# A change to a kernel

A Trainium2 kernel in raw Bass. Each change is traced through the code before it is run; then its result is given, and at the end why.

## The inputs

From the reference program:

~~~python
D_MODEL = 1024
BATCH = 1
SEQ = 256
DEPTH = 2
N_META = 16
N_MIXERS = 2
D_FF = 2816
CONV_WIDTH = 3
GLA_HEADS = 4
GLA_DK = D_MODEL // 2
GLA_DV = D_MODEL
GLA_HEAD_K = GLA_DK // GLA_HEADS
GLA_HEAD_V = GLA_DV // GLA_HEADS
GLA_GATE_RANK = 16
GLA_GATE_NORMALIZER = 16.0
GLA_CHUNK = 64
DEEPNORM_ALPHA = (2.0 * DEPTH) ** 0.25
DEEPNORM_BETA = (8.0 * DEPTH) ** -0.25
LN_EPS = 1e-5
RMS_EPS = 1e-6
N_CONV_LAYERS = (DEPTH + 1) // 2
N_GLA_LAYERS = DEPTH // 2
kernel_name = "hybrid_shortconv_gla_macaron_deepnorm"
_drawn_inputs = setup_inputs
def setup_inputs(seed: int = 0) -> dict:
    key = jax.random.key(seed)
    ks = jax.random.split(key, 16)
    nrm = jax.random.normal
    D, F = D_MODEL, D_FF
    gla_in_width = 2 * GLA_DK + 2 * GLA_DV + GLA_GATE_RANK
    return {
        "x": nrm(ks[0], (BATCH, SEQ, D), jnp.float32),
        "meta_tokens": nrm(ks[1], (N_META, D), jnp.float32),
        "ln_gain": 1.0 + 0.02 * nrm(ks[2], (DEPTH, 3, D), jnp.float32),
        "ln_bias": 0.02 * nrm(ks[3], (DEPTH, 3, D), jnp.float32),
        "ffn_w_in": nrm(ks[4], (DEPTH, 2, D, 2 * F), jnp.float32) * D ** -0.5,
        "ffn_w_out": nrm(ks[5], (DEPTH, 2, F, D), jnp.float32) * (F ** -0.5 * DEEPNORM_BETA),
        "conv_w_in": nrm(ks[6], (N_CONV_LAYERS, D, 3 * D), jnp.float32) * D ** -0.5,
        "conv_w": nrm(ks[7], (N_CONV_LAYERS, CONV_WIDTH, D), jnp.float32) * CONV_WIDTH ** -0.5,
        "conv_w_out": nrm(ks[8], (N_CONV_LAYERS, D, D), jnp.float32) * (D ** -0.5 * DEEPNORM_BETA),
        "gla_w_in": nrm(ks[9], (N_GLA_LAYERS, D, gla_in_width), jnp.float32) * D ** -0.5,
        "gla_w_gate_up": nrm(ks[10], (N_GLA_LAYERS, GLA_GATE_RANK, GLA_DK), jnp.float32) * GLA_GATE_RANK ** -0.5,
        "gla_b_gate": 0.01 * nrm(ks[11], (N_GLA_LAYERS, GLA_DK), jnp.float32),
        "gla_norm_w": 1.0 + 0.02 * nrm(ks[12], (N_GLA_LAYERS, GLA_HEAD_V), jnp.float32),
        "gla_w_out": nrm(ks[13], (N_GLA_LAYERS, GLA_DV, D), jnp.float32) * (GLA_DV ** -0.5 * DEEPNORM_BETA),
    }
def setup_inputs(seed=0):
    import zlib
    import numpy as np
    out = dict(_drawn_inputs(seed))
    spreads = {}
    factors = {'gla_b_gate': 8.0, 'gla_norm_w': 8.0}
    for name, (base, spread) in spreads.items():
        noise = np.random.default_rng([zlib.crc32(name.encode()), seed]).standard_normal(out[name].shape)
        drawn = base * np.exp(spread * noise) if base else spread * noise
        out[name] = __import__('jax').numpy.asarray(drawn.astype(out[name].dtype))
    for name, factor in factors.items():
        out[name] = (out[name] * factor).astype(out[name].dtype)
    return out
~~~

## The kernel

This version passes the check below. Parts that the changes do not touch are left out, as marked.

~~~python
from contextlib import ExitStack
import concourse.bass as bass
from concourse import mybir
F32 = mybir.dt.float32
F32R = mybir.dt.float32r
ALU = mybir.AluOpType
ACT = mybir.ActivationFunctionType
P = 128
LN_EPS = 1e-5
RMS_EPS = 1e-6
RAW = 4
RING = 8
KU = 8
FOLD = 4
def hybrid_trunk(nc, x, meta_tokens, ln_gain, ln_bias, ffn_w_in, ffn_w_out, conv_w_in, conv_w,
                 conv_w_out, gla_w_in, gla_w_gate_up, gla_b_gate, gla_norm_w, gla_w_out, out):
    _, SEQ, D = x.shape
    META = meta_tokens.shape[0]
    DEPTH = ln_gain.shape[0]
    F = ffn_w_out.shape[2]
    TAPS = conv_w.shape[1]
    RANK, DK = gla_w_gate_up.shape[1:]
    T = META + SEQ
    KD = D // P
    KF = F // P
    HEADS = DK // P
    VT = KD // HEADS
    HV = VT * P
    CH = 64
    NC = SEQ // CH
    BEFORE = NC * CH
    REST = T - BEFORE
    HALF = CH // 2
    LATE = T - P
    ALPHA = (2.0 * DEPTH) ** 0.25
    SETS = 3
    PAIRS = 4
    assert D == KU * P and META < CH // 2 and gla_norm_w.shape[1] == HV and DEPTH == 2
    FFN_IN, FFN_OUT = 2 * KF, 3 * KD
    K_PARTS = [(0, 8), (8, 16), (16, KF)]
    GLA_TILES = 1 + KD // 2 + KD // 2 + KD + KD
    unit0, at = {}, 0
    for name, count in [("f0", FFN_IN + FFN_OUT), ("conv", 4 * KD), ("f1", FFN_IN + FFN_OUT),
                        ("f2", FFN_IN + FFN_OUT), ("gla", GLA_TILES + KD), ("f3", FFN_IN + KF)]:
        unit0[name] = at
        at += count
    UNITS = at
    CONV_PARTS = (1, 2, 0)
    FFN_NORM = [0, 2, 3, 5]
    CONV_NORM, GLA_NORM = 1, 4
    LAST_NORM = 3 * DEPTH - 1
    OUT_UNIT = UNITS - KF
    TAIL = UNITS - RING
    TB = SEQ // P
    ctx = ExitStack()
    with ctx:
        def sb(name, shape, dt=F32):
            return ctx.enter_context(nc.sbuf_tensor(name, shape, dt))
        def sem(name):
            return ctx.enter_context(nc.semaphore(name))
        raw = sb("raw_weights", [P, RAW, KU * P])
# ... lines 62 to 68 stand in the diff
        z0_hi = sb("z0_hi", [P, T], F32R)
        minus128 = sb("minus128", [P, P], F32R)
        meanD = sb("meanD", [P, P])
        meanV = sb("meanV", [P, P])
        eps = sb("eps", [P, 2])
        table_warm = sb("table_warm", [P, 1])
        shift = sb("shift", [P, T])
        total = sb("total", [P, T])
        total_sq = sb("total_sq", [P, T])
        sq = sb("sq", [P, 2, T])
        mean = sb("mean", [P, T])
        mean_sq = sb("mean_sq", [P, T])
        var = std = mean_sq
        rstd = sb("rstd", [P, T])
        scaled = sb("scaled", [P, 3, T])
        silu_g = sb("silu_g", [P, SETS, T])
# ... lines 85 to 94 stand in the diff
            const_rows = first.enter_context(nc.sbuf_tensor("const_rows", [P, P], F32))
            count = first.enter_context(nc.sbuf_tensor("count", [P, 512], mybir.dt.int32))
            idle = first.enter_context(nc.sbuf_tensor("idle", [P, 512], mybir.dt.bfloat16))
        with ExitStack() as conv:
            cu = conv.enter_context(nc.sbuf_tensor("cu", [P, 2, TAPS - 1 + T], F32))
            u_sb = conv.enter_context(nc.sbuf_tensor("u_sb", [P, 2, T], F32))
            conv_t = conv.enter_context(nc.sbuf_tensor("conv_t", [P, 2, T], F32))
            yc_hi = conv.enter_context(nc.sbuf_tensor("yc_hi", [P, KD, T], F32R))
            yc_lo = conv.enter_context(nc.sbuf_tensor("yc_lo", [P, KD, T], F32R))
        gla = ctx.enter_context(ExitStack())
        def gb(name, shape, dt=F32):
            return gla.enter_context(nc.sbuf_tensor(name, shape, dt))
        y_hi = gb("y_hi", [P, KD, SEQ], F32R)
        y_lo = gb("y_lo", [P, KD, SEQ], F32R)
        kT = gb("kT", [P, HEADS, T])
        qT = gb("qT", [P, HEADS, SEQ])
        q_pos = gb("q_pos", [P, HEADS, SEQ])
        k_tiles = gb("k_tiles", [P, 2, NC // 2, 5, CH])
        q_late = sq[:, :, 0:LATE]
        gate_area = gb("gate_area", [P, 2, KD * SEQ])
        log_a = gate_area[:, 0, 0:HEADS * T].rearrange("p (h t) -> p h t", h=HEADS)
        soft = gate_area[:, 1, 0:HEADS * T].rearrange("p (h t) -> p h t", h=HEADS)
        o_sb = gate_area[:, 0, 0:KD * SEQ].rearrange("p (m t) -> p m t", m=KD)
        silu_out = gate_area[:, 1, 0:KD * SEQ].rearrange("p (m t) -> p m t", m=KD)
        b_sb = soft
        restart = shift
        d_ref = scaled
        d_last = gb("d_last", [P, 2, BEFORE])
        e_buf = silu_g
        e_last = gb("e_last", [P, BEFORE])
# ... lines 125 to 132 stand in the diff
            bias_row = last_stage.enter_context(nc.sbuf_tensor("bias_row", [P, D], F32))
            moments = last_stage.enter_context(nc.sbuf_tensor("moments", [P, TB, 2, 6], F32))
            mean_var = last_stage.enter_context(nc.sbuf_tensor("mean_var", [P, TB, 2], F32))
            tok_std = last_stage.enter_context(nc.sbuf_tensor("tok_std", [P, TB], F32))
            tok_rstd = last_stage.enter_context(nc.sbuf_tensor("tok_rstd", [P, TB], F32))
        v_tok = gb("v_tok", [P, 2, 3, HV])
        sT = gb("sT", [P, 2, 2, T])
        o_sq = gb("o_sq", [P, VT, SEQ])
# ... lines 141 to 146 stand in the diff
        raw_landed = [sem(f"raw_landed{i}") for i in range(RAW)]
        hi_split, lo_split, unit_used = sem("hi_split"), sem("lo_split"), sem("unit_used")
        rows_landed, gate_landed = sem("rows_landed"), sem("gate_landed")
        meta_landed, x_landed = sem("meta_landed"), [sem("x_landed0"), sem("x_landed1")]
        ident_zeroed, masks_set, fills_done = sem("ident_zeroed"), sem("masks_set"), sem("fills_done")
        consts_turned, consts_ready = sem("consts_turned"), sem("consts_ready")
        x_turned, first_resid = sem("x_turned"), sem("first_resid")
        idle_set, counted = sem("idle_set"), sem("counted")
        xhi_ready, xlo_ready, resid_ready = sem("xhi_ready"), sem("xlo_ready"), sem("resid_ready")
        zghi_ready, zglo_ready, fold_cols = sem("zghi_ready"), sem("zglo_ready"), sem("fold_cols")
        fold_step, fold_ready, alpha_bias_ready = sem("fold_step"), sem("fold_ready"), sem("alpha_bias_ready")
        silu_ready, prod_ready = sem("silu_ready"), sem("prod_ready")
        midhi_ready, mid_ready = sem("midhi_ready"), sem("mid_ready")
        z_ready, shift_meaned, shift_copied = sem("z_ready"), sem("shift_meaned"), sem("shift_copied")
        shifted, sq_ready, total_ready, totals_ready = sem("shifted"), sem("sq_ready"), sem("total_ready"), sem("totals_ready")
        stat_ready, mean_copied, meansq_ready = sem("stat_ready"), sem("mean_copied"), sem("meansq_ready")
        z_summed, sq_summed = sem("z_summed"), sem("sq_summed")
        mean_filled, z0_rounded = sem("mean_filled"), sem("z0_rounded")
        centred, var_ready, std_ready, rstd_ready = sem("centred"), sem("var_ready"), sem("std_ready"), sem("rstd_ready")
        scaled_ready, h_ready = sem("scaled_ready"), sem("h_ready")
        pad_zeroed, u_copied, conv_step, yc_ready = sem("pad_zeroed"), sem("u_copied"), sem("conv_step"), sem("yc_ready")
        gz_ones, gla_evac = sem("gz_ones"), sem("gla_evac")
        logits_made, logits_folded, soft_step, log_a_ready = sem("logits_made"), sem("logits_folded"), sem("soft_step"), sem("log_a_ready")
        alpha_applied, shift_off = sem("alpha_applied"), sem("shift_off")
        restart_set, scanned, diffs_ready = sem("restart_set"), sem("scanned"), sem("diffs_ready")
        exps_ready, kst_ready, decayed = sem("exps_ready"), sem("kst_ready"), sem("decayed")
        gate_zeroed = sem("gate_zeroed")
        late_step, late_ready, margin_set = sem("late_step"), sem("late_ready"), sem("margin_set")
        v_turned, v_tok_ready = sem("v_turned"), sem("v_tok_ready")
        scores_made, scores_copied, scores_masked = sem("scores_made"), sem("scores_copied"), sem("scores_masked")
        o_made, o_copied, o_squared, o_summed = sem("o_made"), sem("o_copied"), sem("o_squared"), sem("o_summed")
        ms_made, rms_root, rms_ready = sem("ms_made"), sem("rms_root"), sem("rms_ready")
        o_scaled = sem("o_scaled")
        y_step, last_step, yhi_ready, y_ready = sem("y_step"), sem("last_step"), sem("yhi_ready"), sem("y_ready")
        resid_turned, resid_copied, row_landed = sem("resid_turned"), sem("resid_copied"), sem("row_landed")
        last_made, z_added, moments_ready, moments_joined = sem("last_made"), sem("z_added"), sem("moments_ready"), sem("moments_joined")
        tok_std_ready, tok_rstd_ready, gained = sem("tok_std_ready"), sem("tok_rstd_ready"), sem("gained")
        out_ready, out_stored = sem("out_ready"), sem("out_stored")
        POOL_LOWS = 5
        Y_CHUNKS = {19: (0, 1), 20: (2,), 21: (3,), 22: (4,), 23: (5,), 24: (6, 7)}
        SPLITS = {9: (14,), 10: (15,), 11: (16,), 12: (17,), 13: (18, 19), 14: (20,), 15: (21, 22), 16: (23,), 17: (24, 25)}
        SPLITS.update({j: (j + RING,) for j in range(18, GLA_TILES - 1)})
        def ln_gain_col(q, k):
            return consts[:, q * KD + k:q * KD + k + 1]
        def ln_bias_col(q, k):
            return consts[:, (6 + q) * KD + k:(6 + q) * KD + k + 1]
        def gain_at(q, k):
            return consts[:, bass.ds(k + q * KD, 1)]
        def conv_col(tap, m):
            return consts[:, bass.ds((12 + tap) * KD + m, 1)]
        def norm_col(vt):
            return consts[:, (12 + TAPS) * KD + vt:(12 + TAPS) * KD + vt + 1]
        def tokens(n):
            return slice(T - n, T)
        def tile_bank(j):
            return 4 + (j - 3) % 3
        block = ctx.enter_context(nc.Block())
        @block.sync
        def _(sp):
            def load(n, source):
                if n >= RAW:
                    sp.wait_ge(lo_split, n + 1 - RAW)
                cols = source.shape[-1]
                dst = raw[:, n % RAW, :].rearrange("p (k c) -> p k c", c=P)[:, 0:source.shape[1], 0:cols]
                sp.dma_start(dst, source).then_inc(raw_landed[n % RAW], 16)
            def columns(w):
                return w.rearrange("(k p) n -> p k n", p=P)
            def load_ffn(f, n0):
                w_in = columns(ffn_w_in[f // 2, f % 2])
                w_out = columns(ffn_w_out[f // 2, f % 2])
                for t in range(KF):
                    load(n0 + 2 * t, w_in[:, :, t * P:(t + 1) * P])
                    load(n0 + 2 * t + 1, w_in[:, :, F + t * P:F + (t + 1) * P])
                if f == 3:
                    for k in range(KF):
                        load(OUT_UNIT + k, ffn_w_out[1, 1, k * P:(k + 1) * P, :].rearrange("p (k c) -> p k c", c=P))
                    return
                for j in range(KD):
                    for u, (k0, k1) in enumerate(K_PARTS):
                        load(n0 + FFN_IN + 3 * j + u, w_out[:, k0:k1, j * P:(j + 1) * P])
# ... lines 227 to 256 left out
        def _(pool):
# ... lines 258 to 263 left out
            for source in (ln_gain.rearrange("l s (k p) -> (l s k) p", p=P),
# ... lines 265 to 267 left out
                pool.dma_start(const_rows[row:row + source.shape[0], :], source).then_inc(rows_landed, 16)
                row += source.shape[0]
# ... lines 270 to 362 left out
            centre(GLA_NORM, SEQ)
            pool.wait_ge(unit_used, unit0["f3"] + FOLD)
# ... lines 365 to 367 left out
        def _(act):
# ... lines 369 to 386 left out
            def round_raw(q, mo, n_tok):
                cols = tokens(n_tok)
                at = slice(mo, mo + 1)
                nc.scalar.activation(zg_hi[:, at, cols], resid[:, at, cols], ACT.Identity,
# ... lines 391 to 444 left out
            def ffn(f, n0, n_tok, q, early=None):
                cols = tokens(n_tok)
                def silu(t):
                    g = KF * f + t
                    if q is not None and 2 * t < FOLD:
                        act.wait_ge(fold_ready, FOLD * q + 2 * t + 1)
                        nc.scalar.activation(silu_g[:, t % SETS, cols], unfolded[:, 2 * t, cols], ACT.Silu,
                                             bias=fold_bias[:, 2 * t:2 * t + 1]).then_inc(silu_ready, 1)
# ... lines 453 to 476 left out
                for t in range(2, KF):
# ... lines 478 to 482 left out
            def last_projection():
                for k in range(KF - RING):
# ... lines 485 to 515 left out
            nc.scalar.activation(consts[:], bank[5][:, 0:consts.shape[1]], ACT.Copy).then_inc(consts_ready, 1)
# ... lines 517 to 523 left out
            def copy_u(m):
                if m == 0:
                    act.wait_ge(fold_ready, FOLD * FFN_NORM[0] + 2)
                    nc.scalar.activation(u_sb[:, 0, :], unfolded[:, 1, :], ACT.Identity,
                                         bias=fold_bias[:, 1:2]).then_inc(u_copied, 1)
# ... lines 529 to 543 left out
            def gate_logit_inputs():
                act.wait_ge(gz_ones, 1)
                act.wait_ge(fold_ready, FOLD * FFN_NORM[2] + 1)
                nc.scalar.activation(gzT[0:RANK, :], unfolded[0:RANK, 0, :], ACT.Identity,
                                     bias=fold_bias[0:RANK, 0:1]).then_inc(gla_evac, 1)
            ffn(2, unit0["f2"], T, FFN_NORM[1], gate_logit_inputs)
            n0 = unit0["gla"]
            def unfolded_k(j):
                act.wait_ge(fold_ready, FOLD * FFN_NORM[2] + j + 1)
                nc.scalar.activation(kT[:, j - 1, :], unfolded[:, j, :], ACT.Identity,
                                     bias=fold_bias[:, j:j + 1]).then_inc(gla_evac, 1)
            def gla_tile(j):
# ... lines 556 to 559 left out
                elif j <= 2 * HEADS:
                    nc.scalar.mul(qT[:, j - 1 - HEADS, :], ps[:, 0:SEQ], float(P) ** -0.5).then_inc(gla_evac, 1)
# ... lines 562 to 566 left out
                else:
# ... lines 568 to 570 left out
                    nc.scalar.activation(silu_out[:, m, :], ps[:, 0:SEQ], ACT.Silu).then_inc(gla_evac, 1)
# ... lines 572 to 623 left out
            for j in range(1, FOLD):
# ... lines 625 to 673 left out
            out_projection(GLA_NORM, n0 + GLA_TILES, 1, SEQ)
            ffn(3, unit0["f3"], SEQ, GLA_NORM)
        @block.vector
        def _(dve):
# ... lines 678 to 723 left out
            def raw_columns(q):
                for what, col in ((0, T), (1, T + 1)):
                    source = consts[:, (6 * what + q) * KD:(6 * what + q + 1) * KD].rearrange("p (k o) -> p k o", o=1)
                    nc.vector.tensor_copy(zg_hi[:, :, col:col + 1], source).then_inc(fold_cols, 1)
                for what, col in ((0, T), (1, T + 1)):
                    source = consts[:, (6 * what + q) * KD:(6 * what + q + 1) * KD].rearrange("p (k o) -> p k o", o=1)
                    dve.wait_ge(fold_cols, 4 * q + 1 + what)
                    nc.vector.tensor_tensor(zg_lo[:, :, col:col + 1], source, zg_hi[:, :, col:col + 1].bitcast(F32),
                                            ALU.subtract).then_inc(fold_cols, 1)
            def raw_low(q, mo, n_tok):
# ... lines 734 to 736 left out
                nc.vector.scalar_tensor_tensor(out=zg_lo[:, at, cols], in0=resid[:, at, cols],
                                               scalar=gain_at(q, mo), in1=zg_hi[:, at, cols].bitcast(F32),
                                               op0=ALU.mult, op1=ALU.subtract).then_inc(zglo_ready, 1)
            def unfold(q, n0, u, n_tok):
# ... lines 741 to 746 left out
                nc.vector.tensor_copy(fold_bias[:, u:u + 1], ps[:, n_tok + 1:n_tok + 2])
                dve.wait_ge(fold_step, FOLD * q + u + 1)
                nc.vector.tensor_tensor(unfolded[:, u, cols], unfolded[:, u, cols], rstd[:, cols],
                                        ALU.mult).then_inc(fold_ready, 1)
            def normalise(q, n_tok, late=None, early=None):
# ... lines 752 to 763 left out
                def x_low(k):
                    dve.wait_ge(xhi_ready, KD * (q + 1) + k + 1)
                    nc.vector.scalar_tensor_tensor(out=x_lo[:, k, cols], in0=resid[:, k, cols], scalar=ln_bias_col(q, k),
# ... lines 767 to 815 left out
            def ffn(f, n0, n_tok, q, early=None):
                cols = tokens(n_tok)
                def gate_times_up(t):
                    g = KF * f + t
                    s = t % SETS
                    dve.wait_ge(silu_ready, g + 1)
                    if q is not None and 2 * t < FOLD:
                        dve.wait_ge(fold_ready, FOLD * q + 2 * t + 2)
                        nc.vector.scalar_tensor_tensor(out=prod[:, s, cols], in0=unfolded[:, 2 * t + 1, cols],
                                                       scalar=fold_bias[:, 2 * t + 1:2 * t + 2], in1=silu_g[:, s, cols],
# ... lines 826 to 832 left out
                    nc.vector.tensor_copy(mid_hi[:, at_t, cols], prod[:, s:s + 1, cols]).then_inc(midhi_ready, 1)
                    dve.wait_ge(midhi_ready, g + 1)
                    nc.vector.tensor_tensor(mid_lo[:, at_t, cols], prod[:, s:s + 1, cols],
                                            mid_hi[:, at_t, cols].bitcast(F32), ALU.subtract).then_inc(mid_ready, 1)
# ... lines 837 to 858 left out
                for t in range(2, KF):
# ... lines 860 to 864 left out
            def last_projection():
                for k in range(KF - RING):
# ... lines 867 to 902 left out
            for k in range(KD):
# ... lines 904 to 906 left out
                nc.vector.tensor_tensor(x_lo[:, k, :], bank[k][:, 0:T], x_hi[:, k, :].bitcast(F32),
# ... lines 908 to 916 left out
            def convolve(m):
# ... lines 918 to 924 left out
                if m == 0:
                    nc.vector.scalar_tensor_tensor(out=cu[:, s, TAPS - 1:TAPS - 1 + T], in0=unfolded[:, 0, :],
                                                   scalar=fold_bias[:, 0:1], in1=u_sb[:, s, :], op0=ALU.add,
                                                   op1=ALU.mult).then_inc(conv_step, 1)
                elif m == 1:
                    nc.vector.scalar_tensor_tensor(out=cu[:, s, TAPS - 1:TAPS - 1 + T], in0=unfolded[:, 3, :],
                                                   scalar=fold_bias[:, 3:4], in1=u_sb[:, s, :], op0=ALU.add,
# ... lines 932 to 945 left out
                if m == 0:
                    nc.vector.scalar_tensor_tensor(out=conv_t[:, 1, :], in0=unfolded[:, 2, :], scalar=fold_bias[:, 2:3],
# ... lines 948 to 956 left out
            def conv_chunk(m):
                n = n0 + 3 * m
                split_lo(n + RING)
                if m == 0:
                    for u in range(1, FOLD):
# ... lines 962 to 996 left out
            def late_decays(h):
# ... lines 998 to 1008 left out
                nc.vector.tensor_copy(q_late[:, h % 2, 0:CH], qT[:, h, SEQ - LATE:SEQ - LATE + CH]).then_inc(late_ready, 1)
                nc.vector.tensor_scalar(q_late[:, h % 2, CH:LATE], qT[:, h, SEQ - LATE + CH:SEQ], decay[:, h, 5:6], None,
# ... lines 1011 to 1014 left out
            def copy_scores(h):
# ... lines 1016 to 1018 left out
                across = SEQ + BEFORE - P + REST
# ... lines 1020 to 1044 left out
            for u in range(1, FOLD):
# ... lines 1046 to 1060 left out
            dve.wait_ge(unit_used, n0 + FOLD)
# ... lines 1062 to 1078 left out
                        scale_o(h)
                if j == 24:
                    y_low(KD - 3)
                    gate_output(KD - 1)
                    y_low(KD - 2)
                    y_low(KD - 1)
                for u in SPLITS.get(j, ()):
                    split_lo(n0 + u)
                if j == 19:
                    for h in range(2, HEADS):
                        invert_rms(h)
                        scale_o(h)
            split_lo(n0 + GLA_TILES - 1 + RING)
            out_projection(GLA_NORM, n0 + GLA_TILES, 1, SEQ)
            ffn(3, unit0["f3"], SEQ, GLA_NORM)
        @block.tensor
        def _(pe):
            def block_of(w, n, k):
                return w[:, n % RING, k * P:(k + 1) * P]
            def multiply(ps, n, source, cols, k0=0, k1=KU, first=True, last=True, ready=None, before_last=None, middles=()):
                hi, lo = source
                if ready is None and before_last is None and not middles:
                    pe.wait_ge(hi_split, n + 1)
                    for k in range(k0, k1):
                        nc.tensor.matmul(ps, block_of(w_hi, n, k - k0), hi[:, k, cols], start=first and k == k0, stop=False)
                    pe.wait_ge(lo_split, n + 1)
                    for k in range(k0, k1):
                        nc.tensor.matmul(ps, block_of(w_lo, n, k - k0), hi[:, k, cols], start=False, stop=False)
                    for k in range(k0, k1):
                        mm = nc.tensor.matmul(ps, block_of(w_hi, n, k - k0), lo[:, k, cols], start=False,
                                              stop=last and k == k1 - 1)
                    mm.then_inc(unit_used, 1)
                    return
                pe.wait_ge(lo_split, n + 1)
                for k in range(k0, k1):
                    if ready is not None:
                        pe.wait_ge(ready[0], ready[1] + k + 1)
                    if before_last is not None and k == k1 - 1:
                        before_last()
                    for at, extra in middles:
                        if k == at:
                            extra()
                    w_h, w_l = block_of(w_hi, n, k - k0), block_of(w_lo, n, k - k0)
                    nc.tensor.matmul(ps, w_h, hi[:, k, cols], start=first and k == k0, stop=False)
                    nc.tensor.matmul(ps, w_h, lo[:, k, cols], start=False, stop=False)
                    mm = nc.tensor.matmul(ps, w_l, hi[:, k, cols], start=False, stop=last and k == k1 - 1)
                mm.then_inc(unit_used, 1)
            def mean_total(q, n_tok):
                pe.wait_ge(z_summed, q + 1)
                nc.tensor.matmul(bank[4][:, 0:n_tok], meanD[:], total[:, tokens(n_tok)], start=True,
                                 stop=True).then_inc(stat_ready, 1)
            def mean_squares(q, n_tok):
                pe.wait_ge(sq_summed, q + 1)
                nc.tensor.matmul(bank[5][:, 0:n_tok], meanD[:], total_sq[:, tokens(n_tok)], start=True,
                                 stop=True).then_inc(stat_ready, 1)
            def multiply_raw(n0, q, n_tok):
                cols = slice(T - n_tok, T + 2)
                def part(u, k0, k1):
                    ps = bank[u][:, 0:n_tok + 2]
                    for k in range(k0, k1):
                        pe.wait_ge(zglo_ready, KD * q + k + 1)
                        w_h, w_l = block_of(w_hi, n0 + u, k), block_of(w_lo, n0 + u, k)
                        nc.tensor.matmul(ps, w_h, zg_hi[:, k, cols], start=k == 0, stop=False)
                        nc.tensor.matmul(ps, w_h, zg_lo[:, k, cols], start=False, stop=False)
                        mm = nc.tensor.matmul(ps, w_l, zg_hi[:, k, cols], start=False, stop=k == KD - 1)
                    if k1 == KD:
                        mm.then_inc(unit_used, 1)
                pe.wait_ge(lo_split, n0 + 1)
                pe.wait_ge(fold_cols, 4 * (q + 1))
                part(0, 0, 5)
                mean_total(q, n_tok)
                mean_squares(q, n_tok)
                part(0, 5, KD - 1)
                pe.wait_ge(lo_split, n0 + 2)
                part(1, 0, KD - 1)
                part(0, KD - 1, KD)
                part(1, KD - 1, KD)
                for u in range(2, FOLD):
                    pe.wait_ge(lo_split, n0 + u + 1)
                    part(u, 0, KD)
# ... lines 1159 to 1165 stand in the diff
                def mean_of_first():
                    pe.wait_ge(z0_rounded, q + 1)
                    nc.tensor.matmul(bank[4][:, 0:n_tok], minus128[:], z0_hi[:, cols], start=True,
                                     stop=True).then_inc(shift_meaned, 1)
                def chunk(mo):
                    ps = bank[6 + mo % 2][:, 0:n_tok]
                    def shift_sum():
                        if mo == 1:
                            mean_of_first()
                        nc.tensor.matmul(ps, minus128[:], z0_hi[:, cols], start=False, stop=False)
                    if mo >= 2:
                        pe.wait_ge(z_ready, KD * q + mo - 1)
                    for u, (k0, k1) in enumerate(k_parts):
                        if mo == 1 and parts == 3 and u == 1:
                            mean_of_first()
                        multiply(ps, n0 + parts * mo + u, source, src_cols, k0, k1, u == 0, u == parts - 1,
                                 ready if mo == 0 else None, shift_sum if mo >= 1 and parts == 1 else None)
                for mo in range(KD):
                    chunk(mo)
            def ffn(f, n0, n_tok, q):
                cols = tokens(n_tok)
                def tile(t, ready=None):
                    g = KF * f + t
                    if t >= PAIRS:
                        pe.wait_ge(mid_ready, g - PAIRS + 1)
                    for half in range(2):
                        multiply(bank[2 * (t % PAIRS) + half][:, 0:n_tok], n0 + 2 * t + half, (x_hi, x_lo), cols,
                                 ready=ready if half == 0 else None)
                if q is None:
                    first_multiply(n0)
                    pe.wait_ge(first_resid, 2)
                    multiply(bank[1][:, 0:T], n0 + 1, (x_hi, x_lo), cols)
                    turn_constants()
                    pe.wait_ge(alpha_applied, 2)
                    tile(1)
                else:
                    multiply_raw(n0, q, n_tok)
                if q is None:
                    pe.wait_ge(consts_ready, 1)
                    pe.wait_ge(alpha_applied, KD - 2)
                tile(2, ready=None if q is None else (xlo_ready, KD * (q + 1)))
                for t in range(3, KF):
                    tile(t)
                pe.wait_ge(mid_ready, KF * f + KF - 2)
                if f == 3:
                    last_projection()
                    return
                out_projection(FFN_NORM[f], n0 + FFN_IN, K_PARTS, (mid_hi, mid_lo), (mid_ready, KF * f), n_tok)
            def first_multiply(n):
                pe.wait_ge(hi_split, n + 1)
                pe.wait_ge(first_resid, 1)
                ps = bank[0][:, 0:T]
                for k in range(KD):
                    pe.wait_ge(xlo_ready, k + 1)
                    nc.tensor.matmul(ps, block_of(w_hi, n, k), x_hi[:, k, :], start=k == 0, stop=False)
                    nc.tensor.matmul(ps, block_of(w_hi, n, k), x_lo[:, k, :], start=False, stop=False)
                pe.wait_ge(lo_split, n + 1)
                for k in range(KD):
                    mm = nc.tensor.matmul(ps, block_of(w_lo, n, k), x_hi[:, k, :], start=False, stop=k == KD - 1)
                mm.then_inc(unit_used, 1)
            def warm_up(count):
                for _ in range(count):
                    nc.tensor.matmul(bank[KD - 1][:], idle[:, 0:P], idle[:], start=True, stop=True)
            def last_projection():
                def turn_residual():
                    pe.wait_ge(mid_ready, 4 * KF)
                    pe.wait_ge(resid_ready, KD * LAST_NORM)
                    for part in range(2 * TB):
                        b, half = part // 2, part % 2
                        for k in range(KD // 2):
                            mm = nc.tensor.transpose(bank[part][:, k * P:(k + 1) * P],
                                                     resid[:, half * KD // 2 + k, META + b * P:META + (b + 1) * P], ident[:])
                        mm.then_inc(resid_turned, 1)
                def accumulate(k, b, half, first, last):
                    toks, cols = slice(META + b * P, META + (b + 1) * P), slice(half * D // 2, (half + 1) * D // 2)
                    ps, slot = bank[4 + 2 * b + half][:], (OUT_UNIT + k) % RING
                    nc.tensor.matmul(ps, mid_hi[:, k, toks], w_hi[:, slot, cols], start=first, stop=False)
                    nc.tensor.matmul(ps, mid_hi[:, k, toks], w_lo[:, slot, cols], start=False, stop=False)
                    return nc.tensor.matmul(ps, mid_lo[:, k, toks], w_hi[:, slot, cols], start=False, stop=last)
                for k in range(KF - RING):
                    pe.wait_ge(lo_split, OUT_UNIT + k + 1)
                    pe.wait_ge(mid_ready, 3 * KF + k + 1)
# ... lines 1248 to 1253 left out
                for k in range(KF - RING, KF):
                    pe.wait_ge(lo_split, OUT_UNIT + k + 1)
                    for half in range(2):
                        mm = accumulate(k, 0, half, False, k == KF - 1)
                mm.then_inc(last_made, 2)
                for half in range(2):
                    for k in range(KF - RING, KF):
                        mm = accumulate(k, 1, half, False, k == KF - 1)
                    mm.then_inc(last_made, 1)
            def turn_constants():
                n_rows = consts.shape[1]
# ... lines 1265 to 1273 left out
            for k in range(KD):
# ... lines 1275 to 1280 left out
                for b in range(SEQ // P):
# ... lines 1282 to 1287 left out
            def conv_chunk(m):
                for part in range(1 if m == 1 else 0, 3):
# ... lines 1290 to 1292 left out
                    multiply(bank[unit % 8][:, 0:T], n0 + unit, (x_hi, x_lo), every,
# ... lines 1294 to 1301 left out
            main = tokens(SEQ)
# ... lines 1303 to 1315 left out
            def scores(h):
# ... lines 1317 to 1323 left out
                def product(keys, first, queries):
                    rows, count = keys.shape[-1], queries.shape[-1]
# ... lines 1326 to 1329 left out
                product(tiles[:, 1, 0:2 * CH], SEQ, q_pos[:, h, P - META:P - META + CH])
                product(tiles[:, 1, CH:3 * CH], SEQ + CH, q_pos[:, h, P - META + CH:2 * P - META])
                product(tiles[:, 1, 3 * CH:5 * CH], SEQ + P, qT[:, h, BEFORE - META:SEQ])
                product(kT[:, h, BEFORE:T], SEQ + P + REST, q_pos[:, h, BEFORE - META:SEQ]).then_inc(scores_made, 1)
            def outputs(h):
# ... lines 1335 to 1338 left out
                for vt in range(VT):
                    v_cols, end = slice(vt * P, (vt + 1) * P), (vt + 1) * SEQ
                    nc.tensor.matmul(bank[3][:, end - SEQ:end], v_tok[:, h % 2, 0, v_cols], sT[:, h % 2, 0, META:T],
# ... lines 1342 to 1347 left out
            def mean_square(h):
                pe.wait_ge(o_summed, h + 1)
                nc.tensor.matmul(bank[1 + h // 2][:, h % 2 * SEQ:(h % 2 + 1) * SEQ], meanV[:], o_sum[:],
                                 start=True, stop=True).then_inc(ms_made, 1)
            multiply_raw(n0, FFN_NORM[2], T)
            for j in range(4, GLA_TILES):
# ... lines 1354 to 1358 left out
                multiply(bank[tile_bank(j)][:, 0:SEQ if short else T], n0 + j, (x_hi, x_lo), cols,
# ... lines 1360 to 1373 left out
            out_projection(GLA_NORM, n0 + GLA_TILES, [(0, KU)], (y_hi, y_lo), (y_ready, 0), SEQ)
            ffn(3, unit0["f3"], SEQ, GLA_NORM)
# ... lines 1376 to 1378 left out
def kernel(**inputs):
# ... lines 1380 to 1385 left out
    for name in _INS:
        a = _np.ascontiguousarray(inputs[name])
        arrays[f"in_{name}_dram"] = a
        args.append(nc.dram_tensor(f"in_{name}_dram", a.shape, _mybir.dt.from_np(a.dtype), kind="ExternalInput").ap())
    for i, (shape, dtype) in enumerate(_OUTS):
        dt = _mybir.dt.from_np(_np.dtype(dtype))
        args.append(nc.dram_tensor(f"out_{i}_dram", shape, dt, kind="ExternalOutput").ap())
# ... lines 1393 to 1396 left out
~~~

## The check

Each version is built for the chip and then run in the instruction-level simulator with its race detector on. The run must end, and the outputs must be finite and agree with the reference within bounds. A version can fail by a data race, a semaphore race, a deadlock, NaN or inf, wrong values, a read of memory that it has not written, or a refusal by the build. The simulator fills memory that was never written with NaN and refuses most reads of bytes that still belong to an earlier tile. The race detector takes semaphore waits and drains, with what follows from them, as order. Queue order serves between TensorE's matmuls and transposes, except in the row-tile case below; on another engine it does not order a compute instruction's write after an earlier compute instruction's read, whatever the distance. It also counts as data races, when nothing orders them, two engines on one PSUM bank and 32-partition quadrant, reads included; two matmuls from different row tiles of one tiling mode into one bank and quadrant; and two Pool instructions in which different Q7 cores both read or both write the same 16 partitions, the cores being counted from each operand's start partition. A wait on an engine's compute instruction covers its earlier compute instructions. Most reads of SBUF or PSUM bytes last written under another tensor's name are refused, padding included.

## Change 1, to the kernel above

~~~diff
--- before.py
+++ after.py
@@ -62,7 +62,7 @@
         w_hi = sb("weights_hi", [P, RING, KU * P], F32R)
         w_lo = sb("weights_lo", [P, RING, KU * P], F32R)
         x_hi = sb("x_hi", [P, KD, T + 16], F32R)[:, :, 0:T]
-        x_lo = sb("x_lo", [P, KD, T + 48], F32R)[:, :, 0:T]
+        x_lo = sb("x_lo", [P, KD, T + 16], F32R)[:, :, 0:T]
         resid = sb("resid", [P, KD, T])
         consts = sb("consts", [P, 6 * KD * 2 + TAPS * KD + VT])
         ident = sb("ident", [P, P])
@@ -85,10 +85,10 @@
         prod = sb("prod", [P, SETS, T])
         alpha_bias = sb("alpha_bias", [P, 6 * KD])
         unfolded = sb("unfolded", [P, FOLD, T])
-        fold_bias = sb("fold_bias", [P, FOLD])
+        fold_bias = sb("fold_bias", [P, FOLD + 24])
         with ExitStack() as inner:
-            mid_hi = inner.enter_context(nc.sbuf_tensor("mid_hi", [P, KF, T], F32R))
-            mid_lo = inner.enter_context(nc.sbuf_tensor("mid_lo", [P, KF, T], F32R))
+            mid_hi = inner.enter_context(nc.sbuf_tensor("mid_hi", [P, KF, T + 16], F32R))
+            mid_lo = inner.enter_context(nc.sbuf_tensor("mid_lo", [P, KF, T + 16], F32R))
         with ExitStack() as first:
             x_tok = first.enter_context(nc.sbuf_tensor("x_tok", [P, SEQ // P, D], F32))
             meta_tok = first.enter_context(nc.sbuf_tensor("meta_tok", [META, D], F32))
@@ -125,8 +125,8 @@
         decay = gb("decay", [P, HEADS, 2 * NC])
         vT = prod[:, 0:2, :]
         with ExitStack() as raw_stage:
-            zg_hi = raw_stage.enter_context(nc.sbuf_tensor("zg_hi", [P, KD, T + 2], F32R))
-            zg_lo = raw_stage.enter_context(nc.sbuf_tensor("zg_lo", [P, KD, T + 2], F32R))
+            zg_hi = raw_stage.enter_context(nc.sbuf_tensor("zg_hi", [P, KD, T + 16], F32R))
+            zg_lo = raw_stage.enter_context(nc.sbuf_tensor("zg_lo", [P, KD, T + 16], F32R))
         with ExitStack() as last_stage:
             z_tok = last_stage.enter_context(nc.sbuf_tensor("z_tok", [P, TB, D], F32))
             gain_row = last_stage.enter_context(nc.sbuf_tensor("gain_row", [P, D], F32))
@@ -141,6 +141,7 @@
         o_sum = gb("o_sum", [P, SEQ])
         rms = gb("rms", [P, HEADS, SEQ])
         y_t = q_pos
+        raw_room = sb("raw_room", [P, 192])
         gzT = sb("gzT", [P, T])
         gate_up = sb("gate_up", [P, DK])
         bank = [ctx.enter_context(nc.psum_tensor(f"bank{i}", [P, 512], F32)) for i in range(8)]
@@ -1159,7 +1160,7 @@
                 pe.wait_ge(mean_copied, q + 1)
                 pe.wait_ge(var_ready, q + 1)
             def out_projection(q, n0, k_parts, source, ready, n_tok):
-                shift_in = 0 if source[0].shape[2] == T else T - n_tok
+                shift_in = T - n_tok if source[0].shape[2] == SEQ else 0
                 src_cols = slice(tokens(n_tok).start - shift_in, T - shift_in)
                 cols = tokens(n_tok)
                 parts = len(k_parts)
~~~

### Trace

1. Hunks in order.
- `x_lo` is now allocated T+16 wide instead of T+48, and is still sliced to 0:T.
- `fold_bias` grows from 4 to 28 columns.
- `mid_hi` and `mid_lo` rows go from T to T+16.
- `zg_hi` and `zg_lo` rows go from T+2 to T+16.
- A new, unused tensor `raw_room` [P,192] sits ahead of `gzT`.
- In `out_projection` on the PE, `shift_in` now tests `shape[2] == SEQ` instead of `== T`.
- No semaphore, bank or instruction count changes.

2. Constants: T=272, SEQ=256, KD=8, KF=22, HEADS=4, VT=2, HV=256, TB=2.
The `with ExitStack()` blocks close, so later tensors reuse the same bytes. Let B be the address after `fold_bias`. Then `inner`, `first`, `conv` and the gla stack all begin at B. B moves by -8·32·4 = -1024 from `x_lo` and +96 from `fold_bias`, a net of -928. Everything after B moves with it.

3. Does `shift_in` pick the right columns for every source?
- f0 to f2 pass `mid_hi`, whose shape[2] is now 288, not 256, so the shift is 0. The old test would have given T-n_tok, also 0 at n_tok=T.
- A conv source of width T=272 gets shift 0, as before.
- The GLA call passes `(y_hi, y_lo)`, width SEQ=256, with n_tok=SEQ. The shift is 16 and `src_cols` = slice(0,256), as before.
- f == 3 takes `last_projection`, which indexes META+b·128 up to 272 directly. That stays inside 288 and reads the same logical columns.

All calls agree with the old values.

4. Are the `zg` columns still consistent? `raw_columns` writes columns T and T+1 of each k. `multiply_raw` reads slice(T-n_tok, T+2), which is 0:274 or 16:274. `round_raw` and `raw_low` write tokens(n_tok). Columns 274..287 are never read by these lines. The matmul width is still n_tok+2, at most 274, inside one 512-column bank.

5. The `mid` padding: `mid_hi[:, at_t, cols]` ends at T, and the printed PE reads take one k with columns up to T. Padding columns 272..287 are neither written nor read, so no unwritten NaN is consumed. Some lines of the ffn bodies are left out, but the printed writes and reads use `cols`.

6. The stack from B, old gla offsets in bytes per partition: y_hi 0..8192, y_lo ..16384, kT ..20736, qT ..24832, q_pos ..28928, k_tiles (2·2·5·64·4=5120) ..34048, gate_area (2·2048·4=16384) ..50432, d_last ..52480, e_last ..53504, decay ..53632. These offsets are unchanged. `mid` was 2·23936 = 47872 and ended inside gate_area. Now `mid_hi` is 0..25344 and `mid_lo` is 25344..50688. The end passes gate_area by 256 bytes, into `d_last`.

7. Is that new overlap live? `mid_lo` row 21 starts at 25344+21·1152 = 49536, and its used part ends at 50624. Columns 224..271 therefore share bytes 50432..50624 with `d_last[:, 0, 0:48]`. This is a real new alias, so order is needed in both directions.

8. First direction: f2 reads `mid_lo` row 21 on the PE, then GLA writes `d_last`. The last such read is in chunk 7, part (16,22), of f2's out projection. GLA's `multiply_raw` waits `zglo_ready` up to KD*q+8 with q=3, and `raw_low` for k=7 works on `resid` column 7, which comes out of that chunk. The gate logits come from `gzT`, written after `fold_ready` at FOLD*FFN_NORM[2]+1, so after that wait. By its name and place in the pipeline `d_last` holds differences of the scanned `b_sb`, which need the logits. Its writer is among the omitted lines. On the visible data flow it comes after the chunk.

9. Second direction: `d_last` is read while making exponentials, and then f3's DVE writes `mid_lo` row 21. That write needs `silu_ready` for g=3·22+21, so tile 21 of f3. That follows `multiply_raw` for q=4, which needs all eight `resid` columns of the GLA out projection, which need `y_ready`. The y values need scores from `k_tiles` and `q_pos`, which need the exponentials. The data chain carries semaphores across the engines. The alias closes on this chain.

10. Could moved rows of `mid` meet a neighbour earlier than before?
- `first` totals 8192+4096+512+2048+1024 = 15872. `const_rows` at 12288..12800 now meets `mid_hi` rows 10 and 11 (11520 and 12672) rather than row 11. Tile 2 onward on the PE waits `consts_ready`, so those rows are written after the constants are turned.
- `idle` at 14848..15872 meets rows 12 and 13. These are also late.
- Row 0 meets `x_tok`, whose transposes feed the first unit.
- `conv` ends at 23968. Its slot-1 pad in `cu` at 1096..1104 now falls in `mid_hi` padding (1088..1152). Slot 0 is in row 0 as before. `yc_lo` now ends inside `mid_hi` row 20. Conv waits for fold q=0, after f0's chunks, and f1's raw product needs the full conv projection.

The pad-zeroing wait is among omitted lines.

11. `zg`: 8·288·4 = 9216 each, from 53632 to 72064. The gla tensors reusing this space are v_tok (6144) to 59776, sT (4352) to 64128, o_sq to 66176, o_sum to 67200, rms to 71296. Does `zg_lo` run over `gzT`, which has a ones row live across stages? `raw_room` takes 192·4 = 768, so 71296..72064, and `gzT` starts at exactly 72064. The overrun is covered to the byte. `last_stage`, with 8192+8192+96+16+8+8 = 16512 bytes of data, ends at 70184, so it stays below.

12. Moved `zg` columns against v_tok, sT, o_sq, o_sum, rms: the T columns of `zg_hi` fall at 53632+1152k+1088, in v_tok for k≤4 and sT after. `zg_lo`'s fall in sT, o_sq, o_sum, rms, and for k=7 in `raw_room` (72000). The same tensors were touched before, and k=7 formerly hit the last bytes of rms. No new tensor is drawn in. The position of `raw_columns(4)` is in omitted lines.

13. Space and legality: the end moves by -1024+96+768 = -160 bytes, so the total shrinks. `raw_room` has no reader or writer, and it is entered into the same outer stack as `gzT`, so release order holds. All starts are multiples of 4 bytes; dtypes stay F32R as written. `fold_bias[:, u:u+1]` keeps its indices; columns 4..27 are unused.

14. Weighing: the change re-pitches rows, and its two side effects are compensated, by the `SEQ` test and by `raw_room`. The riskiest new access is `mid_lo` row 21 over `d_last`. It closes through `pe.wait_ge(zglo_ready, KD * q + k + 1)` in `multiply_raw` on both sides. What remains open is an omitted early fill of `d_last` or a margin. The forecast is a pass.

Verdict before the run: it passes the check (chance of passing: 88 in 100).

### Result

The version passed the check.

## Why change 1 passed

A near version failed with a data race:

~~~text
RaceCondition: Single-core race (core 0)
WRITE(gzT) without proper synchronization with prior op READ(zg_lo) which is PE instruction #5645, but this WRITE is only synchronized with PE instructions through #5619.
Prior Instruction I-11613 :  PE Matmult out=[dt.float32@bank2_set:[[512, 128], [1, 274]]] in=[dt.float32r@zg_lo_set+2016:[[2304, 128], [1, 274]], dt.float32r@weights_hi_set+7040:[[8192, 128], [1, 128]]] start_tensor_calc=False stop_tensor_calc=False tile_size=(128, 128) tile_position=(0, 0) 
[cut]
~~~

From that version to this one:

~~~diff
--- before.py
+++ after.py
@@ -142,4 +142,5 @@
         rms = gb("rms", [P, HEADS, SEQ])
         y_t = q_pos
+        raw_room = sb("raw_room", [P, 192])
         gzT = sb("gzT", [P, T])
         gate_up = sb("gate_up", [P, DK])
~~~

The weakest place is the tail of `zg_lo`. In step 2's offsets the two `zg` tensors start at 53632 and, at 288 columns, take 9216 bytes each, ending at 72064. `rms` ends at 71296. `raw_room = sb("raw_room", [P, 192])` adds exactly 768 bytes, so `gzT` begins at 72064. The old 274-column rows ended at 71168, 128 bytes inside `rms`, which protected the passing kernel.

The near version lacks only that line, so `gzT` began at 71296, under `zg_lo`'s k=7 row (70912 to 72008 used). The message's `zg_lo_set+2016` is 7·288, that row, with bank2, hence u=2. `weights_hi_set+7040` is slot 6, block 7, and GLA unit 236+2 gives 238 % 8 = 6. The write is likely the activation in `gate_logit_inputs`, which waits only for `gz_ones` and for `fold_ready` at `FOLD * FFN_NORM[2] + 1`, the unfolding of unit 0. Unit 2 is multiplied later, as the message's gap between #5619 and #5645 fits.

The deciding rule comes from the message: a write needs synchronisation with the earlier PE read of the same bytes. The geometry comes from the code. `T - n_tok if source[0].shape[2] == SEQ else 0` gives the widened `mid_hi` shift 0, as the old test would at n_tok = T.

On a chip. No chip run of this version is shown, and a pass in the simulator leaves that open.

The trace in hindsight. The forecast was right. Step 11 decided it: the overrun is "covered to the byte". Step 12 is false in "k=7 formerly hit the last bytes of rms": the old `zg_lo` ended at 71168, 128 bytes before the end of `rms` at 71296. Step 11 did not find which read and write would have raced; step 14 ranked `d_last` above `gzT` as the riskiest access. Step 14 is also wrong to count the `SEQ` test as compensating a side effect: by step 3 the old test gives shift 0 for the widened `mid_hi` too. Steps 8, 9, 10 and 12 rest partly on omitted lines: the `d_last` writer and readers, the pad zeroing and the place of the `raw_columns` calls. The pass settles the doubt about an early fill of `d_last` for the simulator's check only.

To carry over. When a row pitch grows in a tensor that shares bytes through a closed ExitStack, recompute its end against the first tensor allocated after the shared area, and check whether that tensor's writer waits for the last reader or only for an earlier unit.
